# A change to a kernel

A Trainium2 kernel in raw Bass. Each change is traced through the code before it is run; then its result is given, and at the end why.

## The inputs

From the reference program:

~~~python
D_MODEL = 1024
BATCH = 1
SEQ = 1024
DEPTH = 2
DEC_BATCH = 1
DEC_SEQ = 512
PAST_LEN = 128
GRID_W = 64
Q_BLOCK = 128
EPS = 1e-6
ROPE_THETA = 10000.0
NEG_INF = -1e30
A_HEADS = 8
A_HEAD_DIM = 64
DILATED_CONFIGS = ((128, 1), (512, 4), (2048, 16))
MLA_HEADS = 8
MLA_Q_RANK = 256
MLA_KV_RANK = 128
MLA_NOPE_DIM = 64
MLA_ROPE_DIM = 32
MLA_V_DIM = 64
C_HEADS = 16
C_KV_HEADS = 4
C_HEAD_DIM = 64
A_WIDTH = A_HEADS * A_HEAD_DIM
B_WIDTH = MLA_HEADS * MLA_V_DIM
AB_WIDTH = A_WIDTH + B_WIDTH
SPLIT_AB = list(np.cumsum([A_WIDTH, A_WIDTH, A_WIDTH, MLA_Q_RANK, MLA_KV_RANK, MLA_ROPE_DIM]))
IN_AB = 3 * A_WIDTH + MLA_Q_RANK + MLA_KV_RANK + MLA_ROPE_DIM + AB_WIDTH
C_WIDTH = C_HEADS * C_HEAD_DIM
C_KV_WIDTH = C_KV_HEADS * C_HEAD_DIM
SPLIT_C = list(np.cumsum([C_WIDTH, C_KV_WIDTH, C_KV_WIDTH]))
IN_C = C_WIDTH + 2 * C_KV_WIDTH + C_WIDTH
N_EVEN_LAYERS = (DEPTH + 1) // 2
N_ODD_LAYERS = DEPTH // 2
kernel_name = "hybrid_dilated_mla_axial_gqa_encoder"
def setup_inputs(seed: int = 0) -> dict:
    key = jax.random.key(seed)
    ks = jax.random.split(key, 16)
    def w(k, shape, fan_in):
        return jax.random.normal(k, shape, jnp.float32) * (fan_in ** -0.5)
    def gain(k, shape):
        return 1.0 + 0.05 * jax.random.normal(k, shape, jnp.float32)
    return {
        "x_prompt": jax.random.normal(ks[0], (BATCH, SEQ, D_MODEL), jnp.float32),
        "x_sample": jax.random.normal(ks[1], (DEC_BATCH, DEC_SEQ, D_MODEL), jnp.float32),
        "norm_pre": gain(ks[2], (DEPTH, D_MODEL)),
        "norm_post": gain(ks[3], (DEPTH, D_MODEL)),
        "w_in_ab": w(ks[4], (N_EVEN_LAYERS, D_MODEL, IN_AB), D_MODEL),
        "mla_q_norm": gain(ks[5], (N_EVEN_LAYERS, MLA_Q_RANK)),
        "w_uq": w(ks[6], (N_EVEN_LAYERS, MLA_Q_RANK, MLA_HEADS * (MLA_NOPE_DIM + MLA_ROPE_DIM)), MLA_Q_RANK),
        "mla_kv_norm": gain(ks[7], (N_EVEN_LAYERS, MLA_KV_RANK)),
        "w_ukv": w(ks[8], (N_EVEN_LAYERS, MLA_KV_RANK, MLA_HEADS * (MLA_NOPE_DIM + MLA_V_DIM)), MLA_KV_RANK),
        "w_out_ab": w(ks[9], (N_EVEN_LAYERS, AB_WIDTH, D_MODEL), AB_WIDTH),
        "w_in_c": w(ks[10], (N_ODD_LAYERS, D_MODEL, IN_C), D_MODEL),
        "c_q_norm": gain(ks[11], (N_ODD_LAYERS, C_HEAD_DIM)),
        "c_k_norm": gain(ks[12], (N_ODD_LAYERS, C_HEAD_DIM)),
        "w_out_c": w(ks[13], (N_ODD_LAYERS, C_WIDTH, D_MODEL), C_WIDTH),
    }
def setup_inputs(seed=0):
    import zlib
    import numpy as np
    out = dict(_drawn_inputs(seed))
    spreads = {}
    factors = {'mla_q_norm': 3.33}
    for name, (base, spread) in spreads.items():
        noise = np.random.default_rng([zlib.crc32(name.encode()), seed]).standard_normal(out[name].shape)
        drawn = base * np.exp(spread * noise) if base else spread * noise
        out[name] = __import__('jax').numpy.asarray(drawn.astype(out[name].dtype))
    for name, factor in factors.items():
        out[name] = (out[name] * factor).astype(out[name].dtype)
    return out
~~~

## The kernel

This version passes the check below. Parts that the changes do not touch are left out, as marked.

~~~python
# ... lines 1 to 3 stand in the diff
F32 = mybir.dt.float32
F32R = mybir.dt.float32r
ALU = mybir.AluOpType
ACT = mybir.ActivationFunctionType
AX_X = mybir.AxisListType.X
P = 128
D = 1024
KT = D // P
SEQ, DEC = 1024, 512
T = SEQ + DEC
CH = 512
NC = T // CH
TT = T // P
EPS = 1e-6
HD = 64
ROPE = 32
BOWN, BCROSS, BLOW = 896, 192, 384
BW = BOWN + 2 * BCROSS
# ... lines 22 to 25 left out
def wait_count(eng, sem, value):
    if isinstance(value, int) and value <= 0:
        return
    eng.wait_ge(sem, value)
# ... lines 30 to 39 left out
class Arena:
    def __init__(self, nc):
        self.nc, self.sems = nc, []
    def sem(self, name):
        self.sems.append(self.nc.alloc_semaphore(name=name))
        return self.sems[-1]
# ... lines 46 to 49 left out
    def scope(self):
        return Scope(self.nc)
class Scope(ExitStack):
# ... lines 53 to 55 left out
    def sb(self, name, shape, dtype=F32):
        return self.enter_context(self.nc.sbuf_tensor(name, shape, dtype))
    def both(self, name, shape):
# ... lines 59 to 64 stand in the diff
    tiles = [("latent", t) for t in range(3)] + [("rope key", 0)] + [("qA", t) for t in range(4)] + [
        ("kA", t) for t in range(4)]
    gates = [("gate", t) for t in range(KT)]
    W = [("x", t, 8, D) for t in range(12)] + [("values", u % 4, 2, D) for u in range(8)] + [
        ("uq", 0, 2, D), ("uq rope", 0, 2, 512), ("ukv", 0, 1, D)] + [("x", 12 + t, 8, D) for t in range(8)]
    V0, L0, G0 = 12, 20, 23
    U = [(tiles[t], t, c) for c in range(NC) for t in range(2)]
# ... lines 72 to 82 left out
    for n, (_, w, _) in enumerate(U):
# ... lines 84 to 95 left out
    LAG = 4
# ... lines 97 to 102 left out
    place = {n: i for i, n in enumerate(order)}
    late = [n for n in order if kind[n] in ("qA", "kA") or n in ropes]
# ... lines 105 to 112 left out
    x_in = [[ar.sem(f"e_x_in{c}_{k}") for k in range(0, KT, 2)] for c in range(NC)]
    x_hi, x_sq, x_sum, x_lo_v, x_lo_p = (ar.sem(f"e_x_{n}") for n in ("hi", "sq", "sum", "lo_v", "lo_p"))
    total, deviation, rstd_ready = ar.sem("e_total"), ar.sem("e_deviation"), ar.sem("e_rstd")
    tok_ready, tok_done = ar.sem("e_tok_ready"), ar.sem("e_tok_done")
    raw_in = [ar.sem(f"e_raw_in{i}") for i in range(2)]
    w_mul, w_hi, w_lo, v_used = (ar.sem(f"e_w_{n}") for n in ("mul", "hi", "lo", "v_used"))
    mm_done, acc_read = ar.sem("e_mm_done"), ar.sem("e_acc_read")
    l_sq, l_add, l_norm, l_hi, l_lo = (ar.sem(f"e_l_{n}") for n in ("sq", "add", "norm", "hi", "lo"))
# ... lines 121 to 127 left out
        XH = sc.sb("e_XH", [P, KT, T], F32R)
        XF, XL = sc.both("e_XL", [P, KT, T])
        LF, LL = sc.both("e_LL", [P, 3, T])
        LH = sc.sb("e_LH", [P, 3, T], F32R)
        rstd = sc.sb("e_rstd", [P, T])
# ... lines 133 to 141 left out
        sq = [sc.sb(f"e_sq{i}", [P, CH]) for i in range(2)]
# ... lines 143 to 145 left out
        acc = sc.banks("e_acc", 6)
        ssb = sc.banks("e_ssb", 2)
        sums = [ssb[:, i * CH:(i + 1) * CH] for i in range(2)]
        block = sc.enter_context(nc.Block())
        def cols(c):
            return slice(c * CH, (c + 1) * CH)
# ... lines 152 to 184 left out
            def load_x(c):
                for k in range(0, KT, 2):
                    sp.dma_start(XF[:, k:k + 2, cols(c)],
                                 A["xT"].rearrange("(k p) t -> p k t", p=P)[:, k:k + 2, cols(c)]
                                 ).then_inc(x_in[c][k // 2], 16)
# ... lines 190 to 249 left out
            def low_weights(w):
                pool.wait_ge(w_hi, w + 1)
                pool.wait_ge(w_mul, w + 1)
                width = W[w][3]
                nc.gpsimd.tensor_tensor(wl[w % 2][:, 0:width], raw[w % 2][:, 0:width],
                                        wh[w % 2][:, 0:width].bitcast(F32), ALU.subtract).then_inc(w_lo, 1)
# ... lines 256 to 298 left out
            def square_sum(i, x):
                wait_count(pe, deviation, i - 1)
                nc.tensor.matmul(sums[i % 2], ones[:], x, start=True, stop=True).then_inc(total, 1)
# ... lines 302 to 384 left out
            def high_weights(w):
                act.wait_ge(w_mul, w + 1)
                if w >= 2 and W[w - 2][0] == "values" and W[w - 2][1] < 3:
                    act.wait_ge(v_used, (w - 2 - V0) // 4 * 3 + W[w - 2][1] + 1)
                elif w >= 2:
                    act.wait_ge(mm_done, last_unit[w - 2] + 1)
                nc.scalar.activation(wh[w % 2][:, 0:W[w][3]], raw[w % 2][:, 0:W[w][3]], ACT.Copy).then_inc(w_hi, 1)
# ... lines 392 to 487 left out
            def reciprocal(i, x):
                dve.wait_ge(deviation, i + 1)
                nc.vector.reciprocal(x, x).then_inc(rstd_ready, 1)
# ... lines 491 to 534 left out
            def low(n):
                i, r = place[n], rows(n)
                out = sl[stage_of(i)][r, :]
                dve.wait_ge(hi_done, i + 1)
                if n in ropes:
                    dve.wait_ge(r_sum, ropes.index(n) + 1)
                    full = ta[ropes.index(n) % 3][r, :]
                else:
                    dve.wait_ge(acc_read, n + 1)
                    full = out
                nc.vector.tensor_tensor(out.bitcast(F32R), full, sh[stage_of(i)][r, :], ALU.subtract
                                        ).then_inc(lo_done, 1)
# ... lines 547 to 588 left out
def inner(nc, ar, S, A, ones, epst, gain):
    V0 = 12
    tiles = [("gate", t) for t in range(2)] + [("qC", t) for t in range(8)] + [("kC", t) for t in range(2)]
    late_gates = [("gate", t) for t in range(2, KT)]
    W = [("x", 10 + t, 8, D) for t in range(2)] + [("x", t, 8, D) for t in range(10)] + [
        ("values", u, 2, 512) for u in range(4)] + [("x", 12 + t, 8, D) for t in range(6)]
    U = [(tiles[t], t, c) for c in range(NC) for t in range(2)]
# ... lines 596 to 605 left out
    for n, (_, w, _) in enumerate(U):
# ... lines 607 to 617 left out
    x_in = [[ar.sem(f"n_x_in{c}_{k}") for k in range(0, KT, 2)] for c in range(NC)]
    x_hi, x_sq, x_sum, x_lo_v, x_lo_p = (ar.sem(f"n_x_{n}") for n in ("hi", "sq", "sum", "lo_v", "lo_p"))
    total, deviation, rstd_ready = ar.sem("n_total"), ar.sem("n_deviation"), ar.sem("n_rstd")
    tok_ready, tok_done = ar.sem("n_tok_ready"), ar.sem("n_tok_done")
    raw_in = [ar.sem(f"n_raw_in{i}") for i in range(2)]
    w_mul, w_hi, w_lo, v_used = (ar.sem(f"n_w_{n}") for n in ("mul", "hi", "lo", "v_used"))
    mm_done, acc_read = ar.sem("n_mm_done"), ar.sem("n_acc_read")
    q_sq, q_sum, q_log, q_rstd = (ar.sem(f"n_q_{n}") for n in ("sq", "sum", "log", "rstd"))
# ... lines 626 to 631 left out
    with ar.scope() as sc:
        XH = sc.sb("n_XH", [P, KT, T], F32R)
        XF, XL = sc.both("n_XL", [P, KT, T])
        rstd = sc.sb("n_rstd", [P, T])
# ... lines 636 to 646 left out
        sq = [sc.sb(f"n_sq{i}", [P, CH]) for i in range(2)]
# ... lines 648 to 650 left out
        acc = sc.banks("n_acc", 6)
        ssb = sc.banks("n_ssb", 2)
        sums = [ssb[:, i * CH:(i + 1) * CH] for i in range(2)]
        block = sc.enter_context(nc.Block())
        def cols(c):
            return slice(c * CH, (c + 1) * CH)
# ... lines 657 to 671 left out
            def load_x(c):
                for k in range(0, KT, 2):
                    sp.dma_start(XF[:, k:k + 2, cols(c)],
                                 S["X1"].rearrange("(k p) t -> p k t", p=P)[:, k:k + 2, cols(c)]
                                 ).then_inc(x_in[c][k // 2], 16)
# ... lines 677 to 729 left out
            def low_weights(w):
                pool.wait_ge(w_hi, w + 1)
                pool.wait_ge(w_mul, w + 1)
                width = W[w][3]
                nc.gpsimd.tensor_tensor(wl[w % 2][:, 0:width], raw[w % 2][:, 0:width],
                                        wh[w % 2][:, 0:width].bitcast(F32), ALU.subtract).then_inc(w_lo, 1)
# ... lines 736 to 770 left out
            def square_sum(i, x):
                wait_count(pe, deviation, i - 1)
                nc.tensor.matmul(sums[i % 2], ones[:], x, start=True, stop=True).then_inc(total, 1)
# ... lines 774 to 845 left out
            def high_weights(w):
                act.wait_ge(w_mul, w + 1)
                if w >= 2 and W[w - 2][0] == "values" and W[w - 2][1] < 3:
                    act.wait_ge(v_used, W[w - 2][1] + 1)
                elif w >= 2:
                    act.wait_ge(mm_done, last_unit[w - 2] + 1)
                nc.scalar.activation(wh[w % 2][:, 0:W[w][3]], raw[w % 2][:, 0:W[w][3]], ACT.Copy).then_inc(w_hi, 1)
# ... lines 853 to 925 left out
        def _(dve):
# ... lines 927 to 981 left out
            def low(n):
                i = qk.index(n)
                dve.wait_ge(r_norm, i + 1)
                dve.wait_ge(hi_done, i + 1)
                nc.vector.tensor_tensor(sl[stage_of(n)][:].bitcast(F32R), ta[i % 3][:], sh[stage_of(n)][:], ALU.subtract
                                        ).then_inc(lo_done, 1)
# ... lines 988 to 990 left out
            for n in range(N):
# ... lines 992 to 998 left out
                if n - 2 in qk and n < v0:
                    low(n - 2)
                if n in (4, 8):
                    prepare(n // 2 - 2)
# ... lines 1003 to 1009 stand in the diff
    LAG = 3
    SLOW_HI, SLOW_LO = (3, 5), (4, 8)
    NA = sum(x[0] == "a" for x in heads)
    stacked = [x[0] != "b" for x in heads]
# ... lines 1014 to 1018 left out
    unit0 = [sum(n_units[:h]) for h in range(NH + 1)]
# ... lines 1020 to 1022 left out
        at, n = [], [0, 0]
# ... lines 1024 to 1039 left out
    def side_of(t, side, sample):
        n = 256 if sample else CH
# ... lines 1042 to 1047 stand in the diff
    in_k3 = [ar.sem(f"{tag}_in_k3{i}") for i in range(2)]
    in_v = [ar.sem(f"{tag}_in_v{i}") for i in range(2)]
    const_in, const_set = ar.sem(f"{tag}_const_in"), ar.sem(f"{tag}_const_set")
    s_ready, e_done, pv_done = (ar.sem(f"{tag}_{n}") for n in ("s_ready", "e_done", "pv_done"))
    p_hi = (ar.sem(f"{tag}_p_hi_act"), ar.sem(f"{tag}_p_hi_dve"))
    p_lo = (ar.sem(f"{tag}_p_lo_pool"), ar.sem(f"{tag}_p_lo_dve"))
    m_ready, m_done, m_both = (ar.sem(f"{tag}_{n}") for n in ("m_ready", "m_done", "m_both"))
    mt_ready, aug_done = ar.sem(f"{tag}_mt"), ar.sem(f"{tag}_aug")
    o_prompt, o_sample = ar.sem(f"{tag}_o_prompt"), ar.sem(f"{tag}_o_sample")
# ... lines 1057 to 1074 stand in the diff
        MS = sc.sb(f"{tag}_MS", [P, NQ, 2])
# ... lines 1076 to 1089 stand in the diff
            o = BOWN + (1 - side) * BCROSS + 32 - P * m
            return t[:, o + v0:o + v1]
        SA = sc.banks(f"{tag}_SA", 2)
        SM = sc.banks(f"{tag}_SM", 2)
# ... lines 1094 to 1099 stand in the diff
        def keys(h):
            k = key_of[h]
            return KA[k % 3], KB[k % 2], VH[k % 2], VL[k % 2]
        def used(t, h, s):
            if h >= NA:
                return t[:]
            if s < 2:
# ... lines 1107 to 1112 stand in the diff
                    [(BD[:], A["bias_dist"]), (BL_[:], A["bias_count"]), (slope[:], A["slopes"])] if NA else []):
                sp.dma_start(dst, src).then_inc(const_in, 16)
            def rows(name, part, i, n):
                return S[name, part][i * n:(i + 1) * n, :]
            def load_max(h):
                kind, i = heads[h][0:2]
                q, k = Q1[h % 3], key_of[h]
                sp.dma_start(q[0:HD, :].bitcast(F32), rows("q" + kind.upper(), "hi", i, HD)).then_inc(in_q[h % 3], 16)
# ... lines 1121 to 1150 left out
            def load_values(h):
                kind, i = heads[h][0:2]
                b = key_of[h] % 2
# ... lines 1154 to 1159 stand in the diff
            load_max(1)
            for h in range(NH + 1):
                if 1 <= h:
                    sp.wait_ge(s_ready, NS * h)
# ... lines 1164 to 1167 left out
                if h == 0 and h + 1 < NH:
                    load_rest(1)
                    if new_key[1]:
# ... lines 1171 to 1176 stand in the diff
                        load_values(h + 1)
                    sp.wait_ge(o_prompt, h)
                    row = heads[h - 1][2]
                    b = (h - 1) % 2
                    sp.dma_start(S["O"][row * HD:(row + 1) * HD, 0:SEQ], OB[b][:, 0:SEQ]).then_inc(st_prompt[b], 16)
                if h < NH:
# ... lines 1183 to 1191 stand in the diff
            return (u - NQ) // 2 * P, (u - NQ) % 2 * CH
        def pair_max_of(u):
            i, cross = u // 2, u % 2
            side, m, sample = (i // 2, i % 2, True) if u < 8 else ((i - NQ) // 4, (i - NQ) % 4, False)
# ... lines 1196 to 1198 left out
        def _(pe):
# ... lines 1200 to 1332 left out
            for g in range(G):
# ... lines 1334 to 1344 left out
                if s == 0:
# ... lines 1346 to 1353 stand in the diff
            if NA:
                act.wait_ge(const_in, 16 * n_const)
                nc.scalar.activation(identr[:], ident[:], ACT.Copy).then_inc(const_set, 1)
            def invert(h, prompt):
                act.wait_ge(pv_done, NS * h + (NS if prompt else 2))
                wait_count(act, o_prompt if prompt else o_sample, h)
                r = RZ[:, 0:SEQ] if prompt else RZ[:, SEQ:T]
# ... lines 1361 to 1366 stand in the diff
                act.wait_ge(s_ready, g + 1)
                wait_count(act, pv_done, g - 3)
                nc.scalar.activation(used(PF[p], h, s), used(SA, h, s), ACT.Exp).then_inc(e_done, 1)
                if s not in SLOW_HI:
                    act.wait_ge(e_done, g + 1)
                    nc.scalar.activation(used(PH[p], h, s), used(PF[p], h, s), ACT.Copy).then_inc(p_hi[0], 1)
                if s == 3 and h > 0:
# ... lines 1374 to 1380 stand in the diff
                nc.vector.memset(KB[b][HD:P, :].bitcast(F32), 1.0).then_inc(const_set, 1)
# ... lines 1382 to 1385 left out
            def bias(h):
                wait_count(dve, s_ready, NS * (h - 2))
# ... lines 1388 to 1417 left out
            def both(h):
                dve.wait_ge(m_done, unit0[h + 1])
                wait_count(dve, mt_ready, 2 * h)
                nc.vector.tensor_tensor(M[:, 0:NP], MH[:, :, 0], MH[:, :, 1], ALU.max).then_inc(m_both, 1)
            def augment(h, prompt):
                dve.wait_ge(mt_ready, 2 * h + prompt + 1)
                wait_count(dve, s_ready, NS * (h - 1))
                n, t0 = (NP, 0) if prompt else (NQ, SEQ)
# ... lines 1426 to 1429 left out
                ).then_inc(aug_done, 1)
            def low(g):
                on, n = hi_at[g]
                p = g % 4
                dve.wait_ge(p_hi[on], n)
# ... lines 1435 to 1440 stand in the diff
                wait_count(dve, (st_prompt if prompt else st_sample)[b], 16 * (h // 2))
                c = slice(0, SEQ) if prompt else slice(SEQ, T)
                out, x, r = OB[b][:, c], (OP if prompt else OS)[0:HD, :], RZ[:, c]
# ... lines 1444 to 1446 left out
                nc.vector.tensor_tensor(out, x, r, ALU.mult).then_inc(o_prompt if prompt else o_sample, 1)
# ... lines 1448 to 1460 left out
            for g in range(G):
# ... lines 1462 to 1485 left out
                if s == 1 and h + 1 < NA:
# ... lines 1487 to 1493 stand in the diff
                pool.wait_ge(b_hi, h + 1)
                pool.wait_ge(b_sum, h + 1)
# ... lines 1496 to 1501 stand in the diff
                h, s = g // NS, g % NS
                if s not in SLOW_LO:
                    on, n = hi_at[g]
                    p = g % 4
                    pool.wait_ge(p_hi[on], n)
                    nc.gpsimd.tensor_tensor(used(PL[p], h, s), used(PF[p], h, s), used(PH[p], h, s).bitcast(F32),
# ... lines 1508 to 1694 stand in the diff
        return nc.dram_tensor(name, shape, F32, kind="Internal").ap()
    S = {"O": scratch("att_out", [32 * HD, T]),
         "X1": scratch("x_mid", [D, T]),
         "gate0": scratch("silu_gate0", [D, T]), "gate1": scratch("silu_gate1", [D, T])}
    for part in ("hi", "lo"):
        for name, shape in (("qA", [512, T]), ("kA", [512, T]), ("vA", [8, P, TT, HD]),
                            ("qB", [512, T]), ("qrB", [256, T]), ("kB", [512, T]), ("krB", [ROPE, T]), ("vB", [8, P, TT, HD]),
                            ("qC", [1024, T]), ("kC", [256, T]), ("vC", [4, P, TT, HD])):
            S[name, part] = scratch(f"{name}_{part}", shape)
    with ar.scope() as sc:
        ones = sc.sb("ones", [P, P])
        epst = sc.sb("epst", [P, 1])
        gpre = [sc.sb(f"gpre{l}", [P, KT]) for l in range(2)]
        gpost = [sc.sb(f"gpost{l}", [P, KT]) for l in range(2)]
# ... lines 1709 to 1724 stand in the diff
        @block.sync
        def _(sp):
            for l in range(2):
                sp.dma_start(gpre[l][:], A["gpre"][l]).then_inc(g_in, 16)
                sp.dma_start(gpost[l][:], A["gpost"][l]).then_inc(g_in, 16)
            sp.wait_ge(g_in, 64)
        @block.vector
        def _(dve):
            nc.vector.memset(ones[:], 1.0).then_inc(c_set, 1)
            nc.vector.memset(epst[:], EPS).then_inc(c_set, 1)
            dve.wait_ge(c_set, 2)
# ... lines 1736 to 1795 left out
    A = {k: nc.dram_tensor(f"in_{k}", v.shape, mybir.dt.from_np(v.dtype), kind="ExternalInput").ap()
         for k, v in arrays.items()}
    A["yT"] = nc.dram_tensor("yT", (D, T), F32, kind="ExternalOutput").ap()
# ... lines 1799 to 1802 left out
~~~

## The check

Each version is built for the chip and then run in the instruction-level simulator with its race detector on. The run must end, and the outputs must be finite and agree with the reference within bounds. A version can fail by a data race, a semaphore race, a deadlock, NaN or inf, wrong values, a read of memory that it has not written, or a refusal by the build. The simulator fills memory that was never written with NaN and refuses most reads of bytes that still belong to an earlier tile. The race detector takes semaphore waits and drains, with what follows from them, as order. Queue order serves between TensorE's matmuls and transposes, except in the row-tile case below; on another engine it does not order a compute instruction's write after an earlier compute instruction's read, whatever the distance. It also counts as data races, when nothing orders them, two engines on one PSUM bank and 32-partition quadrant, reads included; two matmuls from different row tiles of one tiling mode into one bank and quadrant; and two Pool instructions in which different Q7 cores both read or both write the same 16 partitions, the cores being counted from each operand's start partition. A wait on an engine's compute instruction covers its earlier compute instructions. Most reads of SBUF or PSUM bytes last written under another tensor's name are refused, padding included.

## Change 1, to the kernel above

~~~diff
--- before.py
+++ after.py
@@ -1,3 +1,4 @@
+import itertools
 from contextlib import ExitStack
 import concourse.bass as bass
 from concourse import mybir
@@ -59,6 +60,10 @@
         offset = (self.nc.sbuf_base + 31) // 32 * 32
         plain = self.sb(name, shape)
         return plain, self.nc.alloc_sbuf_tensor_at(f"{name}_r", shape, F32R, offset=offset)
+    def here(self):
+        return (self.nc.sbuf_base + 31) // 32 * 32
+    def at(self, name, shape, dtype, offset):
+        return self.nc.alloc_sbuf_tensor_at(name, shape, dtype, offset=offset)
     def banks(self, name, count):
         return self.enter_context(self.nc.psum_tensor(name, [P, count * CH], F32))
 def entry(nc, ar, S, A, ones, epst, gain):
@@ -1003,7 +1008,7 @@
                 if n == v0 - 1:
                     dve.wait_ge(tok_ready, 1)
                     nc.vector.tensor_copy(rtok[:], bank(v0 + 4)[:, 0:TT]).then_inc(tok_done, 1)
-def attention(nc, ar, tag, A, S, heads):
+def attention(nc, ar, l, tag, A, S, heads, gpost, ones, epst, xin, xout):
     NH, NS = len(heads), 10
     G = NH * NS
     NP, NQ = SEQ // P, DEC // P
@@ -1042,6 +1047,14 @@
         t0 = (SEQ if sample else 0) + n * side
         return t[:, t0:t0 + n]
     hi_at, lo_at = counts(SLOW_HI), counts(SLOW_LO)
+    ORDER = (2, 0, 1)
+    NB, NG, EARLY = 5, 4, 6
+    LAST = NH - 1
+    gate_slot = {(LAST - 1, 3): 0, (LAST - 1, 5): 1, (LAST - 1, 7): 2, (LAST - 1, 9): 3,
+                 (LAST, 1): 4, (LAST, 3): 5, (LAST, 5): 6}
+    def gated_before(h, s, slots):
+        h, s = (h, s - slots) if s >= slots else (h - 1, s - slots + NS)
+        return gate_slot.get((h, s))
     in_q = [ar.sem(f"{tag}_in_q{i}") for i in range(3)]
     in_k = [ar.sem(f"{tag}_in_k{i}") for i in range(3)]
     in_q3 = [ar.sem(f"{tag}_in_q3{i}") for i in range(2)]
@@ -1057,18 +1070,31 @@
     z_log, z_inv = ar.sem(f"{tag}_z_log"), ar.sem(f"{tag}_z_inv")
     st_prompt = [ar.sem(f"{tag}_st_prompt{i}") for i in range(2)]
     st_sample = [ar.sem(f"{tag}_st_sample{i}") for i in range(2)]
+    w_in = [ar.sem(f"{tag}_w_in{t}") for t in range(KT)]
+    w_hi, w_lo = ar.sem(f"{tag}_w_hi"), ar.sem(f"{tag}_w_lo")
+    x_in = [ar.sem(f"{tag}_x_in_{n}") for n in ("sample", "sample6", "sample7", "0a", "0b", "1")]
+    g_in = [ar.sem(f"{tag}_g_in{i}") for i in range(NG)]
+    x_gated, x_hi, x_lo = (ar.sem(f"{tag}_x_{n}") for n in ("gated", "hi", "lo"))
+    acc_ready, y_raw, y_sq, y_added = (ar.sem(f"{tag}_{n}") for n in ("acc_ready", "y_raw", "y_sq", "y_added"))
+    sum_ready, y_log, y_rstd = (ar.sem(f"{tag}_{n}") for n in ("sum_ready", "y_log", "y_rstd"))
+    res_in = [ar.sem(f"{tag}_res_in{i}") for i in range(2)]
+    y_scaled, y_ready, y_out = (ar.sem(f"{tag}_{n}") for n in ("y_scaled", "y_ready", "y_out"))
     if NA:
         b_hi, b_sum, b_lo = ar.sem(f"{tag}_b_hi"), ar.sem(f"{tag}_b_sum"), ar.sem(f"{tag}_b_lo")
     with ar.scope() as sc:
+        at_q = sc.here()
         Q1 = [sc.sb(f"{tag}_Q1{i}", [P, T], F32R) for i in range(3)]
         KA = [sc.sb(f"{tag}_KA{i}", [P, T], F32R) for i in range(3)]
         Q3 = [sc.sb(f"{tag}_Q3{i}", [P, T], F32R) for i in range(2)]
         KB = [sc.sb(f"{tag}_KB{i}", [P, T], F32R) for i in range(2)]
+        at_v = sc.here()
         VH = [sc.sb(f"{tag}_VH{i}", [P, TT, 2 * HD], F32R) for i in range(2)]
         VL = [sc.sb(f"{tag}_VL{i}", [P, TT, HD], F32R) for i in range(2)]
+        at_p = sc.here()
         PF = [sc.sb(f"{tag}_PF{i}", [P, 2 * CH]) for i in range(4)]
         PH = [sc.sb(f"{tag}_PH{i}", [P, 2 * CH], F32R) for i in range(4)]
         PL = [sc.sb(f"{tag}_PL{i}", [P, 2 * CH], F32R) for i in range(4)]
+        at_o = sc.here()
         OB = [sc.sb(f"{tag}_OB{i}", [HD, T]) for i in range(2)]
         RZ = sc.sb(f"{tag}_RZ", [HD, T])
         MH = sc.sb(f"{tag}_MH", [P, NP, 2])
@@ -1076,14 +1102,45 @@
         M = sc.sb(f"{tag}_M", [P, 2 * AUG])
         ident = sc.sb(f"{tag}_ident", [P, P])
         negsel = sc.sb(f"{tag}_negsel", [AUG, AUG, P])
+        at_x = sc.here()
+        XF, XL, XH, Y, WF, WL, WH = [], [], [], [], [], [], []
+        wide = (P, KT, CH)
+        for j, (low, high) in enumerate(((None, None), (at_p, at_p + 16384), (at_p + 32768, at_v))):
+            plain, rounded = (sc.both(f"{tag}_XL{j}", wide) if low is None else
+                              (sc.at(f"{tag}_XF{j}", wide, F32, low), sc.at(f"{tag}_XL{j}", wide, F32R, low)))
+            XF.append(plain)
+            XL.append(rounded)
+            XH.append(sc.sb(f"{tag}_XH{j}", wide, F32R) if high is None else sc.at(f"{tag}_XH{j}", wide, F32R, high))
+        for j, place in enumerate((at_o, at_x, at_x + 16384)):
+            Y.append(sc.at(f"{tag}_Y{j}", wide, F32, place))
+        early = [at_q + o for o in (6144, 10240, 14336, 24576, 28672, 32768, 36864, 49152)]
+        late = [at_q + o for o in (0, 18432, 43008, 55296)]
+        for t in range(KT):
+            if t < 2:
+                plain, rounded = sc.both(f"{tag}_WL{t}", [P, D])
+                WH.append(sc.sb(f"{tag}_WH{t}", [P, D], F32R))
+            else:
+                low, high = early[2 * (t - 2):2 * (t - 1)] if t < EARLY else late[2 * (t - EARLY):2 * (t - EARLY + 1)]
+                plain, rounded = sc.at(f"{tag}_WF{t}", [P, D], F32, low), sc.at(f"{tag}_WL{t}", [P, D], F32R, low)
+                WH.append(sc.at(f"{tag}_WH{t}", [P, D], F32R, high))
+            WF.append(plain)
+            WL.append(rounded)
+        G_ = [sc.sb(f"{tag}_G{i}", [P, CH]) for i in range(NG)]
+        R = [sc.at(f"{tag}_res{i}", [P, CH], F32, at_q + o) for i, o in enumerate((40960, 53248))]
+        sq = [sc.at(f"{tag}_sq{i}", [P, CH], F32, at_q + o) for i, o in enumerate((4096, 22528))]
+        sq_sum = sc.at(f"{tag}_sq_sum", [P, CH], F32, at_q + 47104)
+        rstd = sc.at(f"{tag}_rstd", [P, CH], F32, at_q + 59392)
         if NA:
-            identr = sc.sb(f"{tag}_identr", [P, P], F32R)
-            BD, BL_ = sc.sb(f"{tag}_BD", [P, BW]), sc.sb(f"{tag}_BL", [P, BW])
-            slope = sc.sb(f"{tag}_slope", [P, 8])
-            BF = sc.sb(f"{tag}_BF", [P, BLOW])
-            BS = sc.sb(f"{tag}_BS", [P, 2 * CH])
-            Bhi = [sc.sb(f"{tag}_Bhi{i}", [P, BW], F32R) for i in range(3)]
-            Blo = [sc.sb(f"{tag}_Blo{i}", [P, BLOW], F32R) for i in range(2)]
+            place = itertools.accumulate((0, 512, 4 * BW, 4 * BW, 32, 4 * BLOW, 4096, 4 * BW, 4 * BW, 4 * BW, 4 * BLOW),
+                                         initial=at_x)
+            place = list(place)[1:]
+            identr = sc.at(f"{tag}_identr", [P, P], F32R, place[0])
+            BD, BL_ = (sc.at(f"{tag}_{n}", [P, BW], F32, place[1 + i]) for i, n in enumerate(("BD", "BL")))
+            slope = sc.at(f"{tag}_slope", [P, 8], F32, place[3])
+            BF = sc.at(f"{tag}_BF", [P, BLOW], F32, place[4])
+            BS = sc.at(f"{tag}_BS", [P, 2 * CH], F32, place[5])
+            Bhi = [sc.at(f"{tag}_Bhi{i}", [P, BW], F32R, place[6 + i]) for i in range(3)]
+            Blo = [sc.at(f"{tag}_Blo{i}", [P, BLOW], F32R, place[9 + i]) for i in range(2)]
         def own_bias(t, m, n):
             return t[:, 384 - P * m:384 - P * m + n]
         def cross_bias(t, side, m, v0, v1):
@@ -1094,6 +1151,8 @@
         OP = sc.banks(f"{tag}_OP", 2)
         OS = sc.banks(f"{tag}_OS", 1)
         MT = sc.banks(f"{tag}_MT", 1)
+        acc = [SM[:, 0:CH], SM[:, CH:2 * CH], SA[:, 0:CH], SA[:, CH:2 * CH], OS[:]]
+        sums = MT
         block = sc.enter_context(nc.Block())
         n_const = 5 if NA else 2
         n_set = 6 if NA else 5
@@ -1107,6 +1166,14 @@
                 return t[:].rearrange("p (x n) -> p x n", x=2)[:, :, 0:416]
             v0, v1 = near((s - 2) % 4, False)
             return t[:, 0:CH + v1 - v0]
+        def cols(c):
+            return slice(c * CH, (c + 1) * CH)
+        def stages():
+            for period in range(NC + 1):
+                g, a, p = (j if 0 <= j < NC else None for j in (period + 1, period, period - 1))
+                for t in range(KT + 2):
+                    live = t < KT
+                    yield (t, g if live else None, a if live else None, p)
         @block.sync
         def _(sp):
             for dst, src in [(ident[:], A["ident"]), (negsel[:], A["negsel"])] + (
@@ -1154,6 +1221,24 @@
                 vi = i // 4 if kind == "c" else i
                 for t, part in ((VH, "hi"), (VL, "lo")):
                     sp.dma_start(t[b][:, :, 0:HD].bitcast(F32), S["v" + kind.upper(), part][vi]).then_inc(in_v[b], 16)
+            def load_w(t):
+                sp.dma_start(WF[t][:], A[f"w_out{l}"][t]).then_inc(w_in[t], 16)
+            def load_gate(n):
+                c, t = ORDER[n // KT], n % KT
+                sp.dma_start(G_[n % NG][:], S[f"gate{l}"][t * P:(t + 1) * P, cols(c)]).then_inc(g_in[n % NG], 16)
+            def load_x(i, j, t0, t1):
+                rows = S["O"][16 * l * HD:16 * l * HD + D, cols(ORDER[j])].rearrange("(k p) t -> p k t", p=P)
+                sp.dma_start(XF[j][:, t0:t1, :], rows[:, t0:t1, :]).then_inc(x_in[i], 16)
+            def stored_sample(heads):
+                for b in range(2):
+                    sp.wait_ge(st_sample[b], 16 * (heads // 2))
+            def load_res(m):
+                c, t = ORDER[m // KT], m % KT
+                sp.dma_start(R[m % 2][:], xin[t * P:(t + 1) * P, cols(c)]).then_inc(res_in[m % 2], 16)
+            def store(m):
+                j, t = m // KT, m % KT
+                sp.dma_start(xout[t * P:(t + 2) * P, cols(ORDER[j])].rearrange("(k p) t -> p k t", p=P),
+                             Y[j][:, t:t + 2, :]).then_inc(y_out, 16)
             load_max(0)
             load_rest(0)
             load_values(0)
@@ -1171,6 +1256,24 @@
                         load_values(1)
                 if h >= 1 and h + 1 < NH:
                     load_rest(h + 1)
+                if h == LAST - 1:
+                    stored_sample(12)
+                    load_x(0, 0, 0, 6)
+                    for n in range(NG):
+                        load_gate(n)
+                    load_w(0)
+                    load_w(1)
+                if h == LAST:
+                    for n in range(NG, KT):
+                        sp.wait_ge(x_gated, n - NG + 1)
+                        load_gate(n)
+                    stored_sample(14)
+                    load_x(1, 0, 6, 7)
+                    for t in range(2, EARLY):
+                        load_w(t)
+                if h == NH:
+                    for t in range(EARLY, KT):
+                        load_w(t)
                 if h >= 1:
                     sp.wait_ge(pv_done, NS * h)
                     if h + 1 < NH and new_key[h + 1]:
@@ -1183,9 +1286,33 @@
                     sp.wait_ge(o_sample, h + 1)
                     row, b = heads[h][2], h % 2
                     sp.dma_start(S["O"][row * HD:(row + 1) * HD, SEQ:T], OB[b][:, SEQ:T]).then_inc(st_sample[b], 16)
+                if h == LAST:
+                    stored_sample(NH)
+                    load_x(2, 0, 7, 8)
+            for n in range(KT, KT + NG):
+                sp.wait_ge(x_gated, n - NG + 1)
+                load_gate(n)
             for b in range(2):
                 sp.wait_ge(st_prompt[b], 16 * (NH // 2))
-                sp.wait_ge(st_sample[b], 16 * (NH // 2))
+            load_x(3, 1, 0, 4)
+            load_x(4, 1, 4, KT)
+            load_res(0)
+            load_x(5, 2, 0, KT)
+            for t, g, a, p in stages():
+                if g is not None and g * KT + t + NG < NC * KT:
+                    n = g * KT + t + NG
+                    sp.wait_ge(x_gated, n - NG + 1)
+                    load_gate(n)
+                if p is not None and t >= 2:
+                    m = p * KT + t - 2
+                    wait_count(sp, y_ready, m)
+                    if m + 1 < NC * KT:
+                        load_res(m + 1)
+                    if m % 2 == 0 and m > 0:
+                        store(m - 2)
+            sp.wait_ge(y_ready, NC * KT)
+            store(NC * KT - 2)
+            sp.wait_ge(y_out, 16 * NC * KT // 2)
         def max_of(u):
             if u < NQ:
                 return SEQ + u * P, SEQ
@@ -1346,8 +1473,41 @@
                     transpose_max(h, 1)
                 for u in units[some:]:
                     max_unit(h + 1, u)
-            for g in range(G - LAG, G):
+            def product(j, t):
+                n = j * KT + t
+                if t == 0:
+                    pe.wait_ge(x_lo, (j + 1) * KT)
+                if n == 0:
+                    pe.wait_ge(m_done, unit0[NH])
+                if n == 2:
+                    pe.wait_ge(e_done, G)
+                if n == 4:
+                    pe.wait_ge(o_sample, NH)
+                if j == 0:
+                    pe.wait_ge(w_lo, t + 1)
+                wait_count(pe, y_sq, n - NB + 1)
+                for k in range(KT):
+                    ks = slice(k * P, (k + 1) * P)
+                    xh, xl = XH[j][:, k, :], XL[j][:, k, :]
+                    for i, (w, y) in enumerate(((WH, xh), (WH, xl), (WL, xh))):
+                        mm = nc.tensor.matmul(acc[n % NB], w[t][:, ks], y, start=(k + i == 0),
+                                              stop=(k == KT - 1 and i == 2))
+                mm.then_inc(acc_ready, 1)
+            def square_sum(j):
+                if j == 0:
+                    pe.wait_ge(aug_done, 2 * NH)
+                wait_count(pe, y_log, j)
+                pe.wait_ge(y_added, (j + 1) * (KT - 1))
+                nc.tensor.matmul(sums[:], ones[:], sq_sum[:], start=True, stop=True).then_inc(sum_ready, 1)
+            for g in range(G - LAG, G - 1):
                 pv(g)
+            product(0, 0)
+            pv(G - 1)
+            for t, g, a, p in stages():
+                if a is not None and (a, t) != (0, 0):
+                    product(a, t)
+                if t == 0 and p is not None:
+                    square_sum(p)
         @block.scalar
         def _(act):
             nc.scalar.preload_act_table_set("natural_log_exp_and_others")
@@ -1361,6 +1521,19 @@
                 nc.scalar.activation(r, OP[HD:P, :] if prompt else OS[HD:P, :], ACT.Ln).then_inc(z_log, 1)
                 act.wait_ge(z_log, 2 * h + prompt + 1)
                 nc.scalar.activation(r, r, ACT.Exp, scale=-1.0).then_inc(z_inv, 1)
+            def high(n):
+                j, t = n // KT, n % KT
+                act.wait_ge(x_gated, n + 1)
+                nc.scalar.activation(XH[j][:, t, :], XF[j][:, t, :], ACT.Copy).then_inc(x_hi, 1)
+            def high_weights(t):
+                act.wait_ge(w_in[t], 16)
+                nc.scalar.activation(WH[t][:], WF[t][:], ACT.Copy).then_inc(w_hi, 1)
+            def deviation(j):
+                act.wait_ge(sum_ready, j + 1)
+                wait_count(act, y_scaled, j * KT)
+                nc.scalar.activation(rstd[:], sums[:], ACT.Ln, bias=epst[:], scale=1.0 / D).then_inc(y_log, 1)
+                act.wait_ge(y_log, j + 1)
+                nc.scalar.activation(rstd[:], rstd[:], ACT.Exp, scale=-0.5).then_inc(y_rstd, 1)
             for g in range(G):
                 h, s = g // NS, g % NS
                 p = g % 4
@@ -1374,7 +1547,35 @@
                     invert(h - 1, 1)
                 if s == 5:
                     invert(h, 0)
+                n = gated_before(h, s, 1)
+                if n is not None:
+                    high(n)
+                if (h, s) in ((LAST, 2), (LAST, 4)):
+                    high_weights(s // 2 - 1)
+            high(KT - 1)
+            high_weights(2)
+            high_weights(3)
             invert(NH - 1, 1)
+            for t, g, a, p in stages():
+                if a == 0 and t + 4 < KT:
+                    high_weights(t + 4)
+                if g is not None:
+                    high(g * KT + t)
+                if a is not None:
+                    n = a * KT + t
+                    act.wait_ge(acc_ready, n + 1)
+                    if a == 0 and t in (0, 3):
+                        act.wait_ge(st_prompt[t // 3], 16 * (NH // 2))
+                        act.wait_ge(st_sample[t // 3], 16 * (NH // 2))
+                    if a == 0 and t == 6:
+                        act.wait_ge(o_prompt, NH)
+                    nc.scalar.activation(Y[a][:, t, :], acc[n % NB], ACT.Copy).then_inc(y_raw, 1)
+                    wait_count(act, y_added, a * (KT - 1) + max(t - 2, 0))
+                    if t == 0 and a > 0:
+                        act.wait_ge(sum_ready, a)
+                    nc.scalar.activation((sq[t % 2] if t else sq_sum)[:], acc[n % NB], ACT.Square).then_inc(y_sq, 1)
+                if t == 0 and p is not None:
+                    deviation(p)
         @block.vector
         def _(dve):
             for b in range(2):
@@ -1435,6 +1636,17 @@
                 h, s = g // NS, g % NS
                 nc.vector.tensor_tensor(used(PL[p], h, s), used(PF[p], h, s), used(PH[p], h, s).bitcast(F32),
                                         ALU.subtract).then_inc(p_lo[1], 1)
+            def gate(n):
+                j, t = n // KT, n % KT
+                if n in (0, 6, 7, 8, 12, 16):
+                    dve.wait_ge(x_in[(0, 6, 7, 8, 12, 16).index(n)], 16)
+                dve.wait_ge(g_in[n % NG], 16 * (n // NG + 1))
+                nc.vector.tensor_tensor(XF[j][:, t, :], XF[j][:, t, :], G_[n % NG][:], ALU.mult).then_inc(x_gated, 1)
+            def low_part(n):
+                j, t = n // KT, n % KT
+                dve.wait_ge(x_hi, n + 1)
+                nc.vector.tensor_tensor(XL[j][:, t, :], XF[j][:, t, :], XH[j][:, t, :].bitcast(F32), ALU.subtract
+                                        ).then_inc(x_lo, 1)
             def normalise(h, prompt):
                 b, n = h % 2, 2 * h + prompt + 1
                 dve.wait_ge(z_inv, n)
@@ -1487,7 +1699,36 @@
                     both_sample(h + 1)
                 if s == NS - 1 and h + 1 < NH:
                     both(h + 1)
+                n = gated_before(h, s, 2)
+                if n is not None:
+                    low_part(n)
+                if (h, s) in gate_slot:
+                    gate(gate_slot[h, s])
+            gate(KT - 1)
+            low_part(KT - 1)
             normalise(NH - 1, 1)
+            for t, g, a, p in stages():
+                if g is not None:
+                    n = g * KT + t
+                    gate(n)
+                    if t > 0:
+                        low_part(n - 1)
+                    if t == KT - 1:
+                        low_part(n)
+                if p is not None and t >= 2:
+                    m = p * KT + t - 2
+                    y = Y[p][:, t - 2, :]
+                    if t == 2:
+                        dve.wait_ge(y_rstd, p + 1)
+                    nc.vector.tensor_tensor(y, y, rstd[:], ALU.mult).then_inc(y_scaled, 1)
+                    dve.wait_ge(y_scaled, m + 1)
+                    dve.wait_ge(res_in[m % 2], 16 * (m // 2 + 1))
+                    nc.vector.scalar_tensor_tensor(out=y, in0=y, scalar=gpost[:, t - 2:t - 1], in1=R[m % 2][:],
+                                                   op0=ALU.mult, op1=ALU.add).then_inc(y_ready, 1)
+                if a is not None and t > 0:
+                    dve.wait_ge(y_sq, a * KT + t + 1)
+                    wait_count(dve, y_added, a * (KT - 1) + t - 1)
+                    nc.vector.tensor_tensor(sq_sum[:], sq_sum[:], sq[t % 2][:], ALU.add).then_inc(y_added, 1)
         @block.gpsimd
         def _(pool):
             def bias_low(h):
@@ -1496,6 +1737,9 @@
                 wait_count(pool, s_ready, NS * (h - 1))
                 nc.gpsimd.tensor_tensor(Blo[h % 2][:], BF[:], Bhi[h % 3][:, 256:256 + BLOW].bitcast(F32), ALU.subtract
                                         ).then_inc(b_lo, 1)
+            def low_weights(t):
+                pool.wait_ge(w_hi, t + 1)
+                nc.gpsimd.tensor_tensor(WL[t][:], WF[t][:], WH[t][:].bitcast(F32), ALU.subtract).then_inc(w_lo, 1)
             if NA:
                 bias_low(0)
             for g in range(G):
@@ -1508,187 +1752,10 @@
                                             ALU.subtract).then_inc(p_lo[0], 1)
                 if s == 4 and h + 1 < NA:
                     bias_low(h + 1)
-def output_projection(nc, ar, l, S, A, Y, gpost, ones, epst, xin, xout):
-    tag = f"o{l}"
-    row0 = 16 * l
-    NB = 5
-    w_in = [ar.sem(f"{tag}_w_in{t}") for t in range(KT)]
-    w_hi, w_lo = ar.sem(f"{tag}_w_hi"), ar.sem(f"{tag}_w_lo")
-    o_in = [ar.sem(f"{tag}_o_in{n}") for n in ("0a", "0b", "1", "2")]
-    g_in = [ar.sem(f"{tag}_g_in{i}") for i in range(2)]
-    o_gated = ar.sem(f"{tag}_o_gated")
-    x_hi, x_lo = ar.sem(f"{tag}_x_hi"), ar.sem(f"{tag}_x_lo")
-    acc_ready, y_sq, y_added = ar.sem(f"{tag}_acc_ready"), ar.sem(f"{tag}_y_sq"), ar.sem(f"{tag}_y_added")
-    y_raw = ar.sem(f"{tag}_y_raw")
-    sum_ready, sd_ready = ar.sem(f"{tag}_sum_ready"), ar.sem(f"{tag}_sd_ready")
-    rstd_ready = ar.sem(f"{tag}_rstd_ready")
-    res_in = [ar.sem(f"{tag}_res_in{i}") for i in range(2)]
-    y_scaled, y_ready, y_out = ar.sem(f"{tag}_y_scaled"), ar.sem(f"{tag}_y_ready"), ar.sem(f"{tag}_y_out")
-    YF, YR = Y
-    with ar.scope() as sc:
-        WH = sc.sb(f"{tag}_WH", [P, KT, D], F32R)
-        WF, WL = sc.both(f"{tag}_WL", [P, KT, D])
-        XH = [sc.sb(f"{tag}_XH{i}", [P, KT, CH], F32R) for i in range(2)]
-        EF, ER = sc.both(f"{tag}_extra", [P, KT, CH])
-        G = [sc.sb(f"{tag}_G{i}", [P, CH]) for i in range(2)]
-        R = [sc.sb(f"{tag}_res{i}", [P, CH]) for i in range(2)]
-        sq = [sc.sb(f"{tag}_sq{i}", [P, CH]) for i in range(2)]
-        sq_sum = sc.sb(f"{tag}_sq_sum", [P, CH])
-        rstd = sc.sb(f"{tag}_rstd", [P, CH])
-        acc = sc.banks(f"{tag}_acc", NB)
-        sums = sc.banks(f"{tag}_sums", 1)
-        block = sc.enter_context(nc.Block())
-        def cols(c):
-            return slice(c * CH, (c + 1) * CH)
-        def low(c, as_f32r=False):
-            if c == NC - 1:
-                return (ER if as_f32r else EF)[:]
-            return (YR if as_f32r else YF)[:, :, cols(c + 1)]
-        def stages():
-            for period in range(-1, NC + 1):
-                g, a, p = (c if 0 <= c < NC else None for c in (period + 1, period, period - 1))
-                for t in range(KT + 2):
-                    live = t < KT
-                    yield (period, t, g if live else None, a if live else None, p)
-        @block.sync
-        def _(sp):
-            def load_o(i, c, k0, k1):
-                sp.dma_start(low(c)[:, k0:k1, :],
-                             S["O"][row0 * HD:row0 * HD + D, cols(c)].rearrange("(k p) t -> p k t", p=P)[:, k0:k1, :]
-                             ).then_inc(o_in[i], 16)
-            def load_gate(n):
-                c, k = n // KT, n % KT
-                sp.dma_start(G[n % 2][:], S[f"gate{l}"][k * P:(k + 1) * P, cols(c)]).then_inc(g_in[n % 2], 16)
-            def load_w(t):
-                sp.dma_start(WF[:, t, :], A[f"w_out{l}"][t]).then_inc(w_in[t], 16)
-            def load_res(m):
-                c, k = m // KT, m % KT
-                sp.dma_start(R[m % 2][:], xin[k * P:(k + 1) * P, cols(c)]).then_inc(res_in[m % 2], 16)
-            def store(m):
-                c, k = m // KT, m % KT
-                sp.dma_start(xout[k * P:(k + 2) * P, cols(c)].rearrange("(k p) t -> p k t", p=P),
-                             YF[:, k:k + 2, cols(c)]).then_inc(y_out, 16)
-            load_o(0, 0, 0, KT // 2)
-            load_gate(0)
-            load_gate(1)
-            load_o(1, 0, KT // 2, KT)
-            load_w(0)
-            load_w(1)
-            for period, t, g, a, p in stages():
-                if g is not None:
-                    n = g * KT + t
-                    sp.wait_ge(o_gated, n + 1)
-                    if n + 2 < NC * KT:
-                        load_gate(n + 2)
-                if period == -1 and t + 2 < KT:
-                    load_w(t + 2)
-                if period == -1 and t == KT:
-                    load_o(2, 1, 0, KT)
-                    load_res(0)
-                    load_o(3, 2, 0, KT)
-                if p is not None and t >= 2:
-                    m = p * KT + t - 2
-                    wait_count(sp, y_ready, m)
-                    if m + 1 < NC * KT:
-                        load_res(m + 1)
-                    if m % 2 == 0 and m > 0:
-                        store(m - 2)
-            sp.wait_ge(y_ready, NC * KT)
-            store(NC * KT - 2)
-            sp.wait_ge(y_out, 16 * NC * KT // 2)
-        @block.gpsimd
-        def _(pool):
-            for t in range(KT):
-                pool.wait_ge(w_hi, t + 1)
-                nc.gpsimd.tensor_tensor(WL[:, t, :], WF[:, t, :], WH[:, t, :].bitcast(F32), ALU.subtract
-                                        ).then_inc(w_lo, 1)
-        @block.tensor
-        def _(pe):
-            def square_sum(c):
-                wait_count(pe, sd_ready, c)
-                pe.wait_ge(y_added, (c + 1) * (KT - 1))
-                nc.tensor.matmul(sums[:], ones[:], sq_sum[:], start=True, stop=True).then_inc(sum_ready, 1)
-            for period, t, g, a, p in stages():
-                if a is not None:
-                    n = a * KT + t
-                    if t == 0:
-                        pe.wait_ge(x_lo, (a + 1) * KT)
-                    if a == 0:
-                        pe.wait_ge(w_lo, t + 1)
-                    wait_count(pe, y_sq, n - NB + 1)
-                    for k in range(KT):
-                        ks = slice(k * P, (k + 1) * P)
-                        xh, xl = XH[a % 2][:, k, :], low(a, True)[:, k, :]
-                        for j, (w, y) in enumerate(((WH, xh), (WH, xl), (WL, xh))):
-                            mm = nc.tensor.matmul(acc[:, cols(n % NB)], w[:, t, ks], y, start=(k + j == 0),
-                                                  stop=(k == KT - 1 and j == 2))
-                    mm.then_inc(acc_ready, 1)
-                if t == 0 and p is not None:
-                    square_sum(p)
-        @block.scalar
-        def _(act):
-            def high_weights(t):
-                act.wait_ge(w_in[t], 16)
-                nc.scalar.activation(WH[:, t, :], WF[:, t, :], ACT.Copy).then_inc(w_hi, 1)
-            def deviation(c):
-                act.wait_ge(sum_ready, c + 1)
-                wait_count(act, y_ready, c * KT)
-                nc.scalar.activation(rstd[:], sums[:], ACT.Sqrt, bias=epst[:], scale=1.0 / D).then_inc(sd_ready, 1)
-            for period, t, g, a, p in stages():
-                if period == 0 and t < KT - 2:
-                    high_weights(t + 2)
-                if g is not None:
-                    act.wait_ge(o_gated, g * KT + t + 1)
-                    wait_count(act, acc_ready, (g - 1) * KT)
-                    nc.scalar.activation(XH[g % 2][:, t, :], low(g)[:, t, :], ACT.Copy).then_inc(x_hi, 1)
-                if period == -1 and t in (KT - 2, KT - 1):
-                    high_weights(t - (KT - 2))
-                if a is not None:
-                    n = a * KT + t
-                    act.wait_ge(acc_ready, n + 1)
-                    nc.scalar.activation(YF[:, t, cols(a)], acc[:, cols(n % NB)], ACT.Copy).then_inc(y_raw, 1)
-                    wait_count(act, y_added, a * (KT - 1) + max(t - 2, 0))
-                    if t == 0 and a > 0:
-                        act.wait_ge(sum_ready, a)
-                    nc.scalar.activation((sq[t % 2] if t else sq_sum)[:], acc[:, cols(n % NB)], ACT.Square
-                                         ).then_inc(y_sq, 1)
-                if t == 0 and p is not None:
-                    deviation(p)
-        @block.vector
-        def _(dve):
-            def low_part(n):
-                c, k = n // KT, n % KT
-                dve.wait_ge(x_hi, n + 1)
-                nc.vector.tensor_tensor(low(c, True)[:, k, :], low(c)[:, k, :], XH[c % 2][:, k, :].bitcast(F32),
-                                        ALU.subtract).then_inc(x_lo, 1)
-            for period, t, g, a, p in stages():
-                if g is not None:
-                    n = g * KT + t
-                    x_ = low(g)[:, t, :]
-                    if t == 0 or n == KT // 2:
-                        dve.wait_ge(o_in[(0 if t == 0 else 1) if g == 0 else g + 1], 16)
-                    dve.wait_ge(g_in[n % 2], 16 * (n // 2 + 1))
-                    nc.vector.tensor_tensor(x_, x_, G[n % 2][:], ALU.mult).then_inc(o_gated, 1)
-                    if t > 0:
-                        low_part(n - 1)
-                    if t == KT - 1:
-                        low_part(n)
-                if t == 1 and p is not None:
-                    dve.wait_ge(sd_ready, p + 1)
-                    nc.vector.reciprocal(rstd[:], rstd[:]).then_inc(rstd_ready, 1)
-                    dve.wait_ge(rstd_ready, p + 1)
-                if p is not None and t >= 2:
-                    m = p * KT + t - 2
-                    y = YF[:, t - 2, cols(p)]
-                    nc.vector.tensor_tensor(y, y, rstd[:], ALU.mult).then_inc(y_scaled, 1)
-                    dve.wait_ge(y_scaled, m + 1)
-                    dve.wait_ge(res_in[m % 2], 16 * (m // 2 + 1))
-                    nc.vector.scalar_tensor_tensor(out=y, in0=y, scalar=gpost[:, t - 2:t - 1], in1=R[m % 2][:],
-                                                   op0=ALU.mult, op1=ALU.add).then_inc(y_ready, 1)
-                if a is not None and t > 0:
-                    dve.wait_ge(y_sq, a * KT + t + 1)
-                    wait_count(dve, y_added, a * (KT - 1) + t - 1)
-                    nc.vector.tensor_tensor(sq_sum[:], sq_sum[:], sq[t % 2][:], ALU.add).then_inc(y_added, 1)
+                if (h, s) in ((LAST, 4), (LAST, 8)):
+                    low_weights(s // 4 - 1)
+            for t in range(2, KT):
+                low_weights(t)
 def build_trunk(nc, A):
     ar = Arena(nc)
     def scratch(name, shape):
@@ -1709,16 +1776,12 @@
         set_up(nc, ar, ones, epst, gpre, gpost, A)
         consts = (ones, epst, A)
         entry(nc, ar, S, A, ones, epst, gpre[0])
-        attention(nc, ar, "ab", A, S, [("a", i, i) for i in range(8)] + [("b", i, 8 + i) for i in range(8)])
         ar.recycle()
-        with ar.scope() as s1:
-            Y = s1.both("Y0", [P, KT, T])
-            output_projection(nc, ar, 0, S, A, Y, gpost[0], ones, epst, A["xT"], S["X1"])
+        attention(nc, ar, 0, "ab", A, S, [("a", i, i) for i in range(8)] + [("b", i, 8 + i) for i in range(8)],
+                  gpost[0], ones, epst, A["xT"], S["X1"])
         inner(nc, ar, S, A, ones, epst, gpre[1])
         ar.recycle()
-        attention(nc, ar, "c", A, S, [("c", i, 16 + i) for i in range(16)])
-        with ar.scope() as s1:
-            output_projection(nc, ar, 1, S, A, s1.both("Y1", [P, KT, T]), gpost[1], ones, epst, S["X1"], A["yT"])
+        attention(nc, ar, 1, "c", A, S, [("c", i, 16 + i) for i in range(16)], gpost[1], ones, epst, S["X1"], A["yT"])
 def set_up(nc, ar, ones, epst, gpre, gpost, A):
     g_in, c_set = ar.sem("g_in"), ar.sem("c_set")
     with nc.Block() as block:
~~~

### Trace

1. Hunks in order.
- `itertools`; `here()` and `at()` give raw SBUF offsets.
- `attention` takes `l, gpost, ones, epst, xin, xout` and absorbs the projection; `ORDER`, `gate_slot`, `gated_before`.
- About 35 new semaphores.
- Buffers: `XF/XL/XH`, `Y`, `WF/WL/WH`, `G_`, `R`, `sq`, `sq_sum`, `rstd`, mostly laid over attention tensors; bias tensors move to `at_x`.
- `acc` = SM, SA and OS banks; `sums = MT`.
- SP: loads inside the head loop and a tail. PE: `product`, `square_sum`. ACT: `high`, `high_weights`, `deviation`. DVE: `gate`, `low_part`, post-scale. Pool: `low_weights`.
- `output_projection` removed; `ar.recycle()` moved before attention 0.

2. Map from `at_q`. Q1: 0, 6144, 12288. KA: 18432, 24576, 30720. Q3: 36864, 43008. KB: 49152, 55296. `at_v` = 61440; VH 12288 and VL 6144 bytes. `at_p` = 79872, then PF, PH, PL of 16384 each. `at_o` = 129024: OB 12288, RZ 6144. After the small tensors, `at_x` holds XL0 and XH0 (32768), WL0/WH0/WL1/WH1 (16384) and G_ (8192).

3. Space? 147456 + MH 64 + MS 32 + ident 512 + 57344 = 205408, plus M and negsel, plus constants 512 + 32 + 4*32 = 672. AUG is defined in left-out lines. With 12 (NP+NQ) M and negsel take 96 + 6144, total 212320; the Trainium skill's SBUF page gives 224 − 16 KiB = 212992. With 8 it is smaller; a value such as 32 would not fit. It fits for the natural sizes, with a residue of doubt. The bias list ends at 33312 + 1536 = 34848 past `at_x`, inside the reserved 57344.

4. Are bias bytes free at `load_x(0, 0, 0, 6)`? SP at h=14 has `sp.wait_ge(s_ready, NS * h)` = 140. Bias heads are 0..7, so their PE reads end by 80, and PE consumed the DVE/Pool products first. XH0 follows through `x_in`, `x_gated`; `load_w(0)` follows the same wait. Closed.

5. Are W tiles over live Q/K? At h=15 SP has s_ready 150. Head 15 uses Q1[0], Q3[1], and key 15 (ab) or, if keys are shared by four as `vi = i // 4` suggests, key 3 (c): KA[0], KB[1] either way. `early` spans 6144..18432 (Q1[1], Q1[2]), 24576..36864 (KA[1], KA[2]), 36864..40960 (Q3[0]) and 49152..53248 (KB[0]): none of head 15's. `late` takes 0, 18432, 43008, 55296, loaded at h=NH after s_ready 160. R, sq, sq_sum and rstd sit in remaining 2048-byte tails: 40960, 53248, 4096, 22528, 47104, 59392. None meets a W tile, and the head-15 tails are written only after `acc_ready` 1, behind every score. Closed.

6. Does the DRAM `O` hold what is loaded? t covers heads 2t and 2t+1. `stored_sample(12)` waits 96 on each parity: heads 0..11, t=0..5. 14 gives 112 for t=6; 16 gives 128 for t=7. Could a later store on the same semaphore fill 96 early, as the DMA page warns? `normalise` waits `st_sample[b]` at `16 * (h // 2)` before producing head h, and SP issues that store after `o_sample`; head 12's store therefore starts only after 96. One is in flight per semaphore. Prompt chunks follow `st_prompt[b]` 128.

7. Gate pipeline. Slots 0..3 load at h=14. `load_gate(4)` waits x_gated 1, `load_gate(7)` waits 4, which DVE gives at (14,9). `gated_before(15, 0, 1)` maps to (14,9), n=3; the low part of n=3 falls at (15,1). ACT `high` order is 0..6, then 7 after the loop; DVE's `low_part` matches, so x_hi and x_lo counts agree. Later, `load_gate(12)` waits 9 and `load_gate(23)` waits 20; g_in slots are reused only after their gate.

8. Deadlock at the turn? `product(0, 0)` precedes `pv(159)` and waits x_lo 8. That needs gate 7, x_in[2], SP after `stored_sample(16)`, hence o_sample 16 and pv_done 152; it does not need pv(159). w_lo 1 comes from Pool at (15,4), after ACT (15,2). SP loads gates 4..7 and x_in[1] before its waits on pv_done 150 and o_prompt 15, so DVE is not stuck at (15,1)..(15,5). ACT issues `high(7)` before `invert(15, 1)`, and DVE runs `low_part(7)` before `normalise`. No cycle among printed lines.

9. PSUM. n=0,1 use SM after `m_done` unit0[16]. n=2,3 use SA after `e_done` 160. n=4 uses OS after o_sample 16. n=5 returns to SM after y_sq 1, the second of ACT's two reads. MT is reused after aug_done 32 and, for later chunks, after y_log j. OP is not reused. Different engines therefore do not meet in one bank; each product's first matmul has `start`.

10. Overlays in the tail. XF1 over PF and XF2 over PL load after st_prompt 128, hence o_prompt 16, z_inv, pv_done 160: every PV read is over, and p_lo precedes it. XH1 (PH) and XH2 (VH plus part of VL) follow via x_gated. Y0 is 2048 bytes per t: t=0..2 in OB0, 3..5 in OB1, 6..7 in RZ. ACT waits st_prompt and st_sample 128 at t=0 and 3, and o_prompt 16 at 6. Y1 lies over XL0: first write needs acc_ready 9, after product(0,7). Y2 lies over XH0: acc_ready 17. Closed.

11. First reads under names: DMA writes XF and WF; DVE writes XL, Pool writes WL, ACT writes XH and WH, all waited before PE reads. sq_sum is set by Square at t=0 before the first add at y_sq 2. All new two-input operations start at partition 0, and no Pool operand is in PSUM.

12. Stages by hand. Period 0: ACT t=0..3 does `high_weights(4..7)` and w_hi counts stay in order; product(0,4) needs w_lo 5, fed by ACT t=0. Period 1: product(1,0), then `square_sum(0)` on y_added 7; ACT waits sum_ready 1 before rewriting sq_sum; `deviation(0)` then gives y_rstd 1 for DVE at t=2. ACT at t=3 waits y_added 7+1, making sq[1] free. SP t=2: x_gated 19 (gate 18 precedes DVE's post-scale), then load_res(1); t=3 waits y_ready 1. Period 2: `deviation(1)` waits y_scaled 8, reached at period 1 t=9. Period 3 drains; 12 stores meet y_out 192.

13. Numbers: Ln then Exp(−0.5) gives 1/sqrt(sum/D + EPS). DVE's y*rstd is fenced by y_scaled; ACT's y_rstd covers its earlier Y writes. Residual chunk `ORDER[m // KT]` matches the store. Ln and Exp share the named set; `gpost` is now passed per layer.

14. Recycle after `entry`: entry's stores must be complete there, since attention loads S at once without a wait. Attention plus inner semaphores appear to be below the 256 on the core, of which some are reserved; the recycle body is left out.

15. No fault found. The riskiest new accesses are the W loads over Q/K at h=15, closed by `sp.wait_ge(s_ready, NS * h)`, and Y0 over OB, closed by the `st_prompt`/`st_sample` waits. The remaining doubt is SBUF space through the unseen AUG. The forecast is a pass.

Verdict before the run: it passes the check (chance of passing: 82 in 100).

### Result

The version passed the check. It also gave the right result on a Trainium2 chip.

## Why change 1 passed

A near version deadlocked:

~~~text
DeadlockException: Deadlock detected!
simulate(): machine quiescent with 14 timeline(s) still parked — deadlock:
  Core 0: DVE waits for SP, SP waits for PE, PE waits for DVE.
  Core 0: DVE is stuck at I-11083 (EventSemaphore, just before kernel.py:1643): ab_x_in_sample7 (Sem146) is 0 and must be >= 16. SP I-4496 (DMACopy, kernel.py:1231) would add 16, but comes 3 instructions after I-4492, where SP is stuck.
  Core 0: SP is stuck at I-4492 (EventSemaphore, just before kernel.py:1284): ab_pv_done (Sem116) is 159 and must be >= 160.
~~~

From that version to this one:

~~~diff
--- before.py
+++ after.py
@@ -1287,6 +1287,7 @@
                     row, b = heads[h][2], h % 2
                     sp.dma_start(S["O"][row * HD:(row + 1) * HD, SEQ:T], OB[b][:, SEQ:T]).then_inc(st_sample[b], 16)
-            stored_sample(NH)
-            load_x(2, 0, 7, 8)
+                if h == LAST:
+                    stored_sample(NH)
+                    load_x(2, 0, 7, 8)
             for n in range(KT, KT + NG):
                 sp.wait_ge(x_gated, n - NG + 1)
~~~

The most fragile place is the turn on PE: `product(0, 0)` is queued before `pv(G - 1)`, so `pv_done` stays at 159 until that product runs. The product waits `x_lo` 8, hence `gate(KT - 1)` on DVE, hence x_in[2], incremented only by SP's `load_x(2, 0, 7, 8)`. That load must be issued before any SP wait on `pv_done` 160.

The lines under `if h == LAST:` ensure this: `stored_sample(NH)` and the load come in the h=15 trip, after SP's wait for only 150. Head 15's sample store needs `o_sample` 16, and `invert` for a sample waits `NS * h + 2` = 152, so nothing there depends on the 160th.

The near version had the two calls after the loop, behind `sp.wait_ge(pv_done, NS * h)` at h=NH. Its message shows SP at I-4492 with 159 of 160, DVE at I-11083 wanting ab_x_in_sample7, and the load, I-4496, three instructions behind. PE is the third in the cycle; its wait on `x_lo` is read from the code, as the message prints no PE instruction.

The rule comes from the code and the message: an engine stuck on a wait issues nothing after it, so the load cannot overtake.

The trace in hindsight. The forecast was right. Step 8 decided it: it puts `product(0, 0)` before `pv(159)`, follows x_lo 8 to x_in[2], and notes that SP needs only `pv_done` 152 for the sample store and 150 before it. It does not name SP's later wait for 160, the one that the near version met.

The counts 212320 bytes, 34848, 152, 192 and 35 semaphores recompute.

Step 3 rested on AUG, step 5 on the key sharing of the c heads, and step 14 on the recycle body and a guess at the semaphore total; all involve lines left out. The pass settles that the build has the space and semaphores, without showing the value of AUG or the total. The chip's right result is a separate run.

To carry over. When a tail phase is interleaved into a loop's last trips, with one engine's new work queued ahead of its old, trace each load that the new work needs and check that its issuing queue does not first wait for the old work now behind it.
